# A change to a kernel

A Trainium2 kernel in raw Bass. Each change is traced through the code before it is run; then its result is given, and at the end why.

## The inputs

From the reference program:

~~~python
D_MODEL = 1024
BATCH = 1
SEQ = 512
DEPTH = 1
CTX_LEN = 256
GRID_W = 64
EPS = 1e-6
HEAD_DIM = 64
ROPE_THETA = 10000.0
ATT_HEADS = 8
ATT_KV_HEADS = 2
ATT_GROUP = ATT_HEADS // ATT_KV_HEADS
WINDOW = 128
ATT_BLOCK = 128
ATT_Q_W = ATT_HEADS * HEAD_DIM
ATT_KV_W = ATT_KV_HEADS * HEAD_DIM
SSM_HEADS = 8
SSM_HEAD_DIM = 64
SSM_INNER = SSM_HEADS * SSM_HEAD_DIM
SSM_GROUPS = 2
SSM_STATE = 64
SSM_CONV = 3
SSM_CHUNK = 128
SSM_BC_W = SSM_GROUPS * SSM_STATE
SSM_XBC_W = SSM_INNER + 2 * SSM_BC_W
DT_MIN = 0.001
DT_MAX = 0.1
FNET_GROUPS = 8
FNET_GROUP_DIM = 64
FNET_WIDTH = FNET_GROUPS * FNET_GROUP_DIM
SCONV_WIDTH = 512
SCONV_K = 3
N_BRANCHES = 4
BRANCH_W = 512
IN_SIZES = (ATT_Q_W, ATT_KV_W, ATT_KV_W, SSM_INNER, SSM_XBC_W, 2 * SSM_HEADS, FNET_WIDTH, 3 * SCONV_WIDTH)
IN_PROJ_W = sum(IN_SIZES)
N_EXPERTS = 32
N_EXPERT_GROUPS = 8
EXPERTS_PER_GROUP = N_EXPERTS // N_EXPERT_GROUPS
TOP_K = 2
D_EXPERT = 512
EXPERT_BLOCK = 128
~~~

The reference program's inputs, by name, type and shape:

~~~text
x: float32 [1, 512, 1024]
c: float32 [1, 1024]
ctx: float32 [1, 256, 1024]
c_ctx: float32 [1024]
norm1_w: float32 [1, 1024]
norm2_w: float32 [1, 1024]
w_ada: float32 [1, 1024, 6144]
b_ada: float32 [1, 6144]
w_in: float32 [1, 1024, 4112]
attn_sink: float32 [1, 8]
ssm_conv_w: float32 [1, 3, 768]
ssm_conv_b: float32 [1, 768]
ssm_dt_bias: float32 [1, 2, 8]
ssm_a_log: float32 [1, 2, 8]
ssm_d: float32 [1, 8]
ssm_norm_w: float32 [1, 512]
sconv_w: float32 [1, 3, 512]
w_gate: float32 [1, 1024, 4096]
b_gate: float32 [1, 4096]
w_branch: float32 [1, 4, 512, 1024]
w_o: float32 [1, 1024, 1024]
w_router: float32 [1024, 32]
router_bias: float32 [32]
moe_w1: float32 [1, 32, 1024, 512]
moe_w3: float32 [1, 32, 1024, 512]
moe_w2: float32 [1, 32, 512, 1024]
final_norm_w: float32 [1024]
~~~

## The kernel

This version passes the check below. Parts that the changes do not touch are left out, as marked.

~~~python
from contextlib import ExitStack
import numpy as np
import concourse.bass as bass
from concourse import mybir
F32 = mybir.dt.float32
FR = mybir.dt.float32r
I32 = mybir.dt.int32
U32 = mybir.dt.uint32
ALU = mybir.AluOpType
ACT = mybir.ActivationFunctionType
AX = mybir.AxisListType
P = 128
D, KD = 1024, 8
S, NCH = 512, 4
SC, NCC = 256, 2
EPS = 1e-6
NEG = -1.0e30
HD = 64
NE, NG, EPG = 32, 8, 4
BLK = 128
SLOTS = 3
MAXH = 2 * S // (BLK // 2 + 1)
MAXU = SLOTS * MAXH
UNIT = 4096
TILE = 1024
RING, HI_RING = 5, 3
ROUNDS = MAXU // SLOTS
HALF = BLK // 2
NTAB = 2 * (MAXU + 4)
UM = 3 * NTAB
UM_N = UM + 3
VD = P + 16
C_ID, C_LE, C_GE, C_LT, C_GT, C_ONE, C_PERM, C_BD, C_MASK = 0, 128, 256, 384, 512, 640, 768, 896, 1152
C_N = C_MASK + 7 * 128
Q_G1, Q_G2, Q_GF, Q_BADA, Q_BG, Q_CW, Q_CB, Q_SW, Q_SN, Q_C, Q_EPS, Q_EPS4, Q_ZERO, Q_IOTA, Q_DUMP, Q_DST = (
    0, 8, 16, 24, 72, 104, 122, 128, 140, 144, 160, 161, 162, 163, 164, 165)
Q_N = 173
R_DTB, R_ALOG, R_D, R_SINK, R_RB, R_IE, R_IG, R_IB, R_IH = 0, 16, 32, 40, 48, 80, 112, 120, 248
R_N = 376
MIX_ORDER = (3, 2, 0, 1)
def timeline():
    t = [("mr", 0), ("mr", 1), ("ssq",), ("mr", 2), ("ssqc",), ("mr", 3), ("mod", 0)]
    t += [("v",), ("vc",), ("dt",)]
    macc = 0
    def tile(*jobs):
        nonlocal t, macc
        t += [*jobs, ("macc", macc)]
        if macc > 4 and macc % 4 == 1:
            t += [("mod", macc // 4)]
        macc += 1
    for m in range(6):
        tile(("xbc", m), ("xbcc", m))
    tile(("k",), ("kc",))
    for m in range(4):
        tile(("fu", m), *([("rot", 0)] if m == 0 else []))
    t += [("dec",)]
    for m in range(4):
        tile(("q", m), *([("rot", m)] if m else []))
    for m in range(4):
        tile(("cg", m), *([("rot", 4)] if m == 0 else []))
        tile(("sx", m))
        tile(("bg", m))
    for i in range(4):
        tile(("zk", i))
    t += [("macc", 31)] + [("z", c) for c in range(NCH)]
    t += [("xtr", c) for c in (4, 5, 0, 1, 2, 3)] + [("btr", 0), ("btr", 1), ("mod", 8)]
    att_step = 0
    def attention():
        nonlocal att_step
        h, att_step = att_step, att_step + 1
        even = h % 2 == 0
        return ([("O", h // 2 - 2)] * (even and h >= 4) + [("T", h - 2)] * (2 <= h < 34) + [("S", h // 2)] * (even and h < 32))
    t += [("V", 0), ("V", 1), ("F", 0)] + attention() + [("V", 2), ("F", 1)] + attention()
    t += [("V", 3), ("F", 2)] + attention() + [("F", 3)] + attention()
    ssm = [("st", d, k) for k in range(5) for d in range(2)]
    for c in range(NCH):
        for g in range(2):
            ssm += [("G", c, g), ("seg", c, g, 0), ("seg", c, g, 1), ("yoff", c, g), ("y", c, g)]
    ssm += [("ynorm",)] + [None] * 3 + [("ytr", c) for c in range(NCH)]
    point = 0
    def side():
        nonlocal point
        point += 1
        if point % 2 == 1 and att_step < 35:
            return attention()
        if ssm and (point % 2 == 0 or point % 4 == 3 or len(ssm) < 5):
            return [x for x in [ssm.pop(0)] if x]
        return []
    for i, n in enumerate(MIX_ORDER):
        if i == 3:
            t += [x for x in ssm if x]
            ssm = []
        for d in range(8):
            t += [("gate", n, d)] + side() + side() + [("proj", n, d)] + side() + side()
    for d in range(8):
        t += [("wo", d)] + ([("sw",)] if d == 1 else []) + ([("rtk", d - 2)] if d > 1 else [])
    t += [("rtk", 6), ("ssq2",), ("rtk", 7), ("rt",)] + [("h2tr", c) for c in range(NCH)] + [("cnt",), ("bexp",), ("tab",)]
    return t
def tile_of(s):
    k = s[0]
    if k in ("xbc", "xbcc"):
        return "xbc", s[1]
    if k in ("k", "kc"):
        return (k[0],)
    if k in ("fu", "q", "cg", "sx", "bg", "zk", "gate", "wo", "macc"):
        return s
    if k == "proj":
        return "branch", s[1], s[2] // 2
    return None
def is_split(x):
    return x[0] not in ("macc", "branch")
def tile_order():
    steps, order, first, last = timeline(), [], {}, {}
    for i, s in enumerate(steps):
        x = tile_of(s)
        if x is not None:
            if x not in last:
                order.append(x)
                first[x] = i
            last[x] = s
    cut = [x for x in order if is_split(x)]
    need = dict(first)
    for i, x in enumerate(cut):
        need[x] = first[cut[i - 2]] - 0.5 if i > 1 else 0
    soonest = len(steps)
    for x in reversed(order):
        if x[0] != "macc":
            soonest = need[x] = min(need[x], soonest)
    return sorted(order, key=lambda x: need[x]), last
ROT3 = {"xbc", "xbcc", "k", "kc", "v", "vc", "fu", "q", "rot", "cg", "sx", "bg", "wo"}
def bank_plan(steps):
    used, plan, rot = {}, {}, 0
    for s in steps:
        k = s[0]
        if k in ROT3:
            b = rot % 3
            rot += 1
        elif k in ("gate", "proj", "O"):
            b = ("gate", "proj", "O").index(k)
        elif k == "S":
            b = 3
        elif k == "sw":
            b = 5
        elif k == "h2tr":
            b = 3 + s[1] % 2 * 2
        elif k in ("V", "T"):
            b = 5
        elif k in ("xtr", "btr", "F", "ytr"):
            b = 3 + s[1] % 2 * 4
        elif k in ("G", "y") and s[1] >= 2:
            b = 3
        elif k == "seg" and s[1] >= 2 and s[3]:
            b = 5
        elif k == "ssq2" or s == ("mod", 0):
            b = 0
        elif k == "ssqc":
            b = 1
        elif k == "ssq":
            b = 3
        elif k in ("ynorm", "macc", "zk", "rtk", "dt"):
            continue
        elif k == "mr":
            b = 4 + s[1]
        elif k == "z":
            b = 3 + s[1]
        elif k == "rt":
            b = 7
        elif k == "cnt":
            b = 2
        elif k == "tab":
            b = 2
        else:
            b = 7
        used[b] = used.get(b, 0) + 1
        plan[s] = (b, used[b])
        if k == "S" and len(head(2 * s[1])[3]) > 4:
            used[2] = used.get(2, 0) + 1
            plan["S5", s[1]] = (2, used[2])
    return plan
def head(h):
    blk, g, j = h // 8, h % 2, h // 2 % 4
    if blk == 0:
        return blk, g, j, [0, 1, 4, 5], 3 * P
    keys = [4, 5] + [c for c in (blk - 1, blk, blk + 1) if c < NCH]
    return blk, g, j, keys, 0
def hd_index(h):
    return h % 2 * 4 + h // 2 % 4
def chunk_cols(c):
    return c * P if c < NCH else S + 2 + (c - NCH) * P
class Tally:
    def __init__(self, eng):
        self.eng, self.count, self.last = eng, {}, None
    def __call__(self, sem, value=None):
        n = self.count.get(sem.name, 0) + 1 if value is None else value
        self.count[sem.name] = n
        self.last = (sem, n)
        return sem, 1
    def settle(self):
        if self.last:
            self.eng.wait_ge(*self.last)
            self.last = None
def build(nc, xT, ctxT, adaw, stream, consts, cossin, dft, cols, rows, wv, wrt, umap, wa, wb, w2, h2d, ybuf, outT):
    ctx = ExitStack()
    BASE = 16512
    def at(name, off, shape, dt=F32):
        return nc.alloc_sbuf_tensor_at(name, shape, dt, offset=BASE + off)
    ring = at("ring", 0, [P, RING, TILE])
    ring_lo = at("ring_lo", 0, [P, RING, TILE], FR)
    ring_hi = at("ring_hi", RING * TILE * 4, [P, HI_RING, TILE], FR)
    Hhi = at("Hhi", 32768, [P, KD, S], FR)
    Hlo = at("Hlo", 177344, [P, KD, S], FR)
    ada = [at(f"ada{i}", o, [P, UNIT]) for i, o in enumerate((32768, 73728, 90112, 177344))]
    modrow = at("modrow", 110784, [2, 4, S])
    ada_ring = at("ada_ring", 149696, [P, 2, TILE])
    Hx = at("Hx", 141504, [P, KD, S])
    hcx = at("hcx", 157888, [P, KD, SC])
    hchi = at("hchi", 118976, [P, KD, SC], FR)
    hclo = at("hclo", 49152, [P, KD, SC], FR)
    mhi = at("mhi", 110784, [P, KD, S], FR)
    mlo = at("mlo", 49152, [P, KD, S], FR)
    dftm = at("dftm", 49152, [P, 2, NCH, S])
    merged = at("merged", 49152, [P, KD, S])
    sq = at("sq", 49152, [P, 12, S])
    ropet = at("ropet", 65536, [P, 4, S])
    V = at("V", 65536, [P, 2, NCH * 256])
    E = at("E", 65536, [P, 2, S])
    Am = at("Am", 65536 + 4096, [P, 2, S])
    pads = at("pads", 73728, [P, 2, 772])
    acc = at("acc", 73728 + 6176, [P, 2, 772])
    th = at("th", 73728 + 12352, [P, 2, 772])
    sc = at("sc", 73728, [P, 3, 640])
    gth = at("gth", 73728 + 10240, [P, S])
    xdd = at("xdd", 73728 + 12288, [P, S])
    ytmp = at("ytmp", 73728 + 14336, [P, 3, 256])
    amx = at("amx", 73728 + 17408, [P, 32, 8])
    xbcT = at("xbcT", 92288, [P, 6, 770])
    prevS = at("prevS", 92288, [P, 2, NCH, 256])
    tmpS = at("tmpS", 92288 + 8192, [P, 2, 256])
    Gm = at("Gm", 92288 + 10240, [P, 2, P])
    uT = at("uT", 110784, [P, NCH, S])
    attT = at("attT", 118976, [P, 4, S])
    qT = at("qT", 127168, [P, 4, S])
    dts = at("dts", 127168, [P, 8, 96])
    WV = at("WV", 130240, [P, KD, VD])
    ssmT = at("ssmT", 127168, [P, 4, S])
    kT = at("kT", 135360, [P, S])
    kcT = at("kcT", 137408, [P, SC])
    vt = at("vt", 138432, [P, 6, P])
    scT = at("scT", 141504, [P, 4, S])
    zs = at("zs", 149696, [P, NCH, S])
    xs = at("xs", 157888, [P, 6, S])
    btm = at("btm", 157888 + 12288, [P, 6, P])
    cs = at("cs", 173248, [P, 2, S])
    xd = at("xd", 173248, [P, 2, S])
    H = at("H", 177344, [P, KD, S])
    CT = at("CT", 193728, [P, C_N])
    o = 193728 + C_N * 4
    def up(n):
        return (n + 31) // 32 * 32
    QC = at("QC", o, [P, Q_N]); o += up(Q_N * 4)
    RW = at("RW", o, [P, R_N]); o += up(R_N * 4)
    rsx = at("rsx", o, [P, S]); macc = [at("macc0", o, [P, S]), at("macc1", 170176, [P, S])]; mtmp = at("mtmp", o, [P, S]); o += up(2048)
    mods = at("mods", o, [P, 48, 2]); o += up(384)
    A1 = at("A1", o, [P, KD, 2]); o += up(64)
    half = at("half", o, [P, 56]); o += up(224)
    sil = at("sil", o, [P, 16]); o += up(64)
    dtv = at("dtv", o, [P, 6, 16]); o += up(384)
    dta = at("dta", o, [P, 6, 16]); o += up(384)
    ea = at("ea", o, [P, 16]); o += up(64)
    dec = at("dec", o, [P, 6, 48]); o += up(1152)
    wdd = at("wdd", o, [P, 6, 16]); o += up(384)
    cds = at("cds", o, [P, 6, 2, 4]); o += up(192)
    sqw = at("sqw", o, [P, 1]); o += 32
    yst = at("yst", o, [P, 12]); o += up(64)
    rsc = at("rsc", o, [P, SC])
    PT = [at("PT0", 73728 + 7680, [P, 640]), at("PT1", o, [P, 640])]; o += 2560
    assert o <= 229368 - BASE, o
    ering = at("ering", 0, [P, SLOTS, 3, UNIT])
    sqs = at("sqs", 32768, [P, KD, S])
    hA = at("hA", 81920, [P, KD, S])
    h2t = at("h2t", 114688, [P, NCH, D])
    m0 = SLOTS * 3 * UNIT * 4
    WR = at("WR", m0, [P, KD, NE]); m0 += 1024
    um = at("um", m0, [P, UM_N]); m0 += up(UM_N * 4)
    ru = at("ru", m0, [P, 2]); m0 += 32
    vrow = at("vrow", m0, [P, 2, NTAB]); m0 += up(2 * NTAB * 4)
    swk = at("swk", m0, [P, KD, NE]); g16 = at("g16", m0, [P, 4, NCH, 16]); m0 += 1024
    swv = at("swv", m0, [P, NE]); m0 += 128
    rst = at("rst", m0, [P, 2, NCH]); m0 += 32
    lg = at("lg", m0, [P, NCH, NE]); m0 += 512
    both = at("both", m0, [P, 2, NCH, NE]); sel = at("sel", m0, [P, NCH, NE]); m0 += 512
    selm = at("selm", m0, [P, NCH, NE]); m0 += 512
    oh = at("oh", m0, [P, 2, NCH, NE]); m0 += 1024
    asg = at("asg", m0, [P, NCH, NE]); m0 += 512
    w32 = at("w32", m0, [P, NCH, NE]); m0 += 512
    w32b = at("w32b", m0, [P, NCH, NE]); m0 += 512
    g8 = at("g8", m0, [P, 6, NCH, 8]); m0 += 768
    sml = at("sml", m0, [P, 16, NCH]); m0 += 256
    cnt = at("cnt", m0, [P, 4, NE]); m0 += 512
    ucat = at("ucat", m0, [P, 4, 2 * NE]); m0 += 1024
    slotf = at("slotf", m0, [P, 2, NCH]); m0 += 32
    wts = at("wts", m0, [P, 2, NCH]); m0 += 32
    bex = at("bex", m0, [P, 2 * NE]); m0 += 256
    bec = at("bec", m0, [P, 2]); m0 += 32
    brow = at("brow", m0, [1, P], I32); m0 += 512
    nbk = at("nbk", m0, [1, 2], I32); m0 += 32
    bpf = at("bpf", m0, [P, 4, 8]); m0 += 128
    bpi = at("bpi", m0, [P, 2, 8], I32); m0 += 64
    tabd = at("tabd", m0, [P, NTAB], U32); m0 += up(NTAB * 4)
    tabt = at("tabt", m0, [P, NTAB], U32); m0 += up(NTAB * 4)
    idx = at("idx", m0, [P, 4], U32); m0 += 32
    xr = [at(f"xr{h}", m0 + 2048 * h, [P, S]) for h in range(2)]; m0 += 4096
    pa = at("pa", m0, [P, NCH + 1, NE])
    onep = at("onep", m0 + 2048, [P, 8, BLK]); oneb = at("oneb", m0 + 6144, [P, 8, NTAB])
    xs_ = [at(f"xs_{h}", m0 + 2048 * h, [P, S]) for h in range(2)]; m0 += 4096
    ysb = [at(f"ysb{h}", m0 + 2048 * h, [P, S]) for h in range(2)]; m0 += 4096
    sg = [at(f"sg{h}", m0 + 1024 * h, [P, S // 2]) for h in range(2)]; m0 += 2048
    at_ = [at(f"at_{h}", m0 + 1024 * h, [P, S // 2]) for h in range(2)]; m0 += 2048
    assert m0 <= 177344, m0
    gat = at("gat", 0, [P, 2, NCH, D])
    fin = at("fin", 32768, [P, NCH, D])
    sq3 = at("sq3", 49152, [P, KD, S])
    x2 = at("x2", 98304, [P, KD, S])
    rs2 = at("rs2", 114688, [P, S])
    psum = ctx.enter_context(nc.psum_tensor("psum", [P, 8, 512], F32))
    def bk(b, n=1):
        return psum[:, b:b + n, :].rearrange("p b n -> p (b n)")
    steps = timeline()
    plan = bank_plan(steps)
    full = [ctx.enter_context(nc.semaphore(f"bank_full{i}")) for i in range(8)]
    empty = [ctx.enter_context(nc.semaphore(f"bank_read{i}")) for i in range(8)]
    def sem(name):
        return ctx.enter_context(nc.semaphore(name))
    x_in, c_in, const_in, cs_in, dft_in, small_in = map(sem, "x_in c_in const_in cs_in dft_in small_in".split())
    tile_in = [sem(f"tile_in{i}") for i in range(RING)]
    ada_tile = [sem(f"ada_tile{i}") for i in range(2)]
    ada_in = [sem(f"ada_in{i}") for i in range(4)]
    hi_ready, lo_ready, hhi_ready, hlo_ready, zk_done, mhi_ready, mlo_ready = map(
        sem, "hi_ready lo_ready hhi_ready hlo_ready zk_done mhi_ready mlo_ready".split())
    wv_in, macc_ready, sum_ready = sem("wv_in"), sem("macc_ready"), sem("sum_ready")
    x_again, wr_in, um_in = sem("x_again"), sem("wr_in"), sem("um_in")
    dve_c, act_c, pool_c = sem("dve_chain"), sem("act_chain"), sem("pool_chain")
    sq_ready, silu_e, sil_ready = map(sem, "sq_ready silu_e sil_ready".split())
    hm_ready, h_ready, padz = map(sem, "hm_ready h_ready padz".split())
    conv_done, tanh_done, xbc_ready, rope_ready = map(sem, "conv_done tanh_done xbc_ready rope_ready".split())
    dt_abs, dt_exp, dta_ready, ea_ready, wdd_ready, cds_ready = map(sem, "dt_abs dt_exp dta_ready ea_ready wdd_ready cds_ready".split())
    z_tanh, sc_ready = sem("z_tanh"), sem("sc_ready")
    smax_ready, exp_done, prob_ready = sem("smax_ready"), sem("exp_done"), sem("prob_ready")
    xdd_ready, am_ready, xd_ready = map(sem, "xdd_ready am_ready xd_ready".split())
    m_ready, gm_ready, y_done, ysq_done, ystd, ynorm_done = map(sem, "m_ready gm_ready y_done ysq_done ystd ynorm_done".split())
    gate_done, merge_done = sem("gate_done"), sem("merge_done")
    xt_full, xs_ready, h_full, sig_ready, a1_done, act_ready = [
        [sem(f"{name}{h}") for h in range(2)] for name in "xt_full xs_ready h_full sig_ready a1_done act_ready".split()]
    at_full, at_ready, y_full, y_read, y_out, xr_in = [
        [sem(f"{name}{h}") for h in range(2)] for name in "at_full at_ready y_full y_read y_out xr_in".split()]
    w13_free, xr_zero, idx_used, gathers_out, rows_home = map(sem, "w13_free xr_zero idx_used gathers_out rows_home".split())
    idx_ready = [sem(f"idx_ready{q}") for q in range(4)]
    w_in = [[sem(f"w_in{j}_{k}") for k in range(3)] for j in range(SLOTS)]
    gat_in, h2_out, tab_ready = [sem(f"gat_in{c}") for c in range(NCH)], sem("h2_out"), sem("tab_ready")
    fin_ready, fT_full, x2_ready, sq3_ready, ssq3_full, std3, out_ready, out_done, lg_ready, slot_ready = map(
        sem, "fin_ready fT_full x2_ready sq3_ready ssq3_full std3 out_ready out_done lg_ready slot_ready".split())
    sq2_ready, ha_ready, sum2_ready, half_ready = map(sem, "sq2_ready ha_ready sum2_ready half_ready".split())
    sq7_ready, swk_ready, rst_ready = map(sem, "sq7_ready swk_ready rst_ready".split())
    rexp, asg_ready, pa_ready, bex_ready, oneb_ready, route_done = map(
        sem, "rexp asg_ready pa_ready bex_ready oneb_ready route_done".split())
    order, last_use = tile_order()
    raw_index = {}
    for x in order:
        same = sum((y[0] == "macc") == (x[0] == "macc") for y in raw_index)
        raw_index[x] = same
    split_tiles = [x for x in order if is_split(x)]
    split_index = {x: i for i, x in enumerate(split_tiles)}
    split_at = {}
    for s_ in timeline():
        x_ = tile_of(s_)
        if x_ in split_index and x_ not in [tile_of(q_) for q_ in split_at]:
            if split_index[x_] + 2 < len(split_tiles):
                split_at[s_] = split_index[x_] + 2
    def place(x):
        return ada_ring[:, raw_index[x] % 2, :] if x[0] == "macc" else ring[:, raw_index[x] % RING, :]
    def hi_place(x):
        return ring_hi[:, split_index[x] % HI_RING, :]
    def lo_place(x):
        return ring_lo[:, raw_index[x] % RING, :]
    def arrived(eng, x):
        n = 2 if x[0] == "macc" else RING
        i = raw_index[x]
        eng.wait_ge((ada_tile if x[0] == "macc" else tile_in)[i % n], 16 * (i // n + 1))
    def released(eng, x):
        s = last_use[x]
        if s[0] == "macc":
            eng.wait_ge(macc_ready, s[1] + 1)
        elif s[0] == "zk" and s[1] < 3:
            eng.wait_ge(zk_done, s[1] + 1)
        else:
            job_full(eng, ("z", 3) if s[0] == "zk" else s)
    def job_full(eng, s):
        b, n = plan[s]
        eng.wait_ge(full[b], n)
    def job_read(eng, s):
        b, n = plan[s]
        eng.wait_ge(empty[b], n)
    def claim(eng, s):
        b, n = plan[s]
        if n > 1:
            eng.wait_ge(empty[b], n - 1)
        return b
# ... lines 408 to 413 left out
    def _(sp):
# ... lines 415 to 425 left out
        for i, x in enumerate(order):
            ada_side = x[0] == "macc"
            before, n = rings[ada_side], 2 if ada_side else RING
            if len(before) >= n:
                released(sp, before[-n])
            elif ada_side:
# ... lines 432 to 435 left out
            sp.dma_start(place(x), stream[i]).then_inc((ada_tile if ada_side else tile_in)[j], 16)
            if x == ("wo", 2):
                job_full(sp, ("gate", MIX_ORDER[-1], 7))
                job_full(sp, ("proj", MIX_ORDER[-1], 7))
                sp.dma_start(WR[:, :, :], wrt).then_inc(wr_in, 16)
                sp.dma_start(um[:, :], umap).then_inc(um_in, 16)
# ... lines 442 to 480 left out
    def _(pe):
        def mm(out, lhsT, rhs, start, stop):
            return nc.tensor.matmul(out, lhsT, rhs, start=start, stop=stop)
        ID = CT[:, C_ID:C_ID + P]
        def three(out, w_hi, w_lo, h_hi, h_lo, start, stop):
            mm(out, w_hi, h_hi, start, False)
            mm(out, w_hi, h_lo, False, False)
            return mm(out, w_lo, h_hi, False, stop)
        def to_columns(u):
            job_read(pe, ("mr", u))
            if u == 0:
                pe.wait_ge(const_in, 16)
            for j in range(4):
                o = (4 * u + j) * 2
                ins = mm(bk(0)[:, o:o + 2], modrow[:, u, j * P:j * P + P], CT[0:2, C_ID:C_ID + 2], True, True)
            return ins
        def split_there(x):
            pe.wait_ge(hi_ready, split_index[x] + 1)
            pe.wait_ge(lo_ready, split_index[x] + 1)
        def project(s, cols, x, ctx_side):
            b = claim(pe, s)
            hi, lo = hi_place(x), lo_place(x)
            h_hi, h_lo = (hchi, hclo) if ctx_side else (Hhi, Hlo)
            for k in range(KD):
                ins = three(bk(b)[:, 0:cols], hi[:, k * P:k * P + P], lo[:, k * P:k * P + P], h_hi[:, k, :], h_lo[:, k, :],
                            k == 0, k == KD - 1)
            return ins.then_inc(full[b], 1)
        for s in steps:
            k0 = s[0]
            if k0 in ("ssq", "ssqc"):
# ... lines 511 to 519 left out
                ins.then_inc(full[b], 1)
            elif k0 == "mod" and s[1]:
                b = claim(pe, s)
                pe.wait_ge(macc_ready, 4 * s[1])
# ... lines 524 to 629 left out
            elif k0 == "G":
# ... lines 631 to 633 left out
                mm(bk(b)[:, 0:P], xbcT[g * 64:g * 64 + 64, 4, o:o + P], xbcT[g * 64:g * 64 + 64, 5, o:o + P],
                   True, True).then_inc(full[b], 1)
            elif k0 == "seg":
                c, g, d = s[1:]
                b = claim(pe, s)
# ... lines 639 to 687 left out
            elif k0 == "T":
                h = s[1]
                b = claim(pe, s)
                pe.wait_ge(prob_ready, h + 1)
                if h % 2 and ("S5", (h + 1) // 2) in plan:
                    job_read(pe, ("S5", (h + 1) // 2))
                for i in range(len(head(h)[3])):
                    ins = nc.tensor.transpose(bk(b, 2)[:, i * P:i * P + P], sc[:, h % 3, i * P:i * P + P], ID)
                ins.then_inc(full[b], 1)
            elif k0 == "O":
# ... lines 698 to 703 left out
                for i, c in enumerate(keys):
                    for g in range(2):
                        ins = mm(bk(b)[g * 64:g * 64 + 64, 0:P], vt[:, c, g * 64:g * 64 + 64], PT[g][:, i * P:i * P + P],
                                 i == 0, i == len(keys) - 1)
                ins.then_inc(full[b], 1)
            elif k0 == "gate":
                split_there(s)
                project(s, S, s, False)
            elif k0 == "proj":
# ... lines 713 to 716 left out
                if d % 2 == 0:
                    arrived(pe, tile_of(s))
                src = {3: scT, 2: uT, 0: attT, 1: ssmT}[n]
                for k in range(4):
                    o = k * 256 + d % 2 * P
                    ins = mm(bk(b), place(tile_of(s))[:, o:o + P], src[:, k, :], k == 0, k == 3)
                ins.then_inc(full[b], 1)
            elif k0 == "wo":
                d = s[1]
                b = claim(pe, s)
                split_there(s)
                hi, lo = hi_place(s), lo_place(s)
                for k in range(KD):
                    if d == 0:
                        pe.wait_ge(mhi_ready, k + 1)
                        pe.wait_ge(mlo_ready, k + 1)
                    ins = three(bk(b), hi[:, k * P:k * P + P], lo[:, k * P:k * P + P], mhi[:, k, :], mlo[:, k, :],
                                k == 0, k == KD - 1)
                ins.then_inc(full[b], 1)
# ... lines 736 to 743 left out
            elif k0 == "sw":
                b = claim(pe, s)
                pe.wait_ge(swk_ready, 1)
                for k in range(KD):
                    ins = mm(bk(b)[:, 0:NE], CT[:, C_ONE:C_ONE + P], swk[:, k, :], k == 0, k == KD - 1)
                ins.then_inc(full[b], 1)
            elif k0 == "rtk":
# ... lines 751 to 787 left out
        XT, HB, AT, YB = [bk(0), bk(1)], [bk(2), bk(3)], [bk(4), bk(5)], [bk(6), bk(7)]
        def tokens_in(h, count):
            pe.wait_ge(xr_in[h], 16 * count)
            for q in range(4):
                ins = nc.tensor.transpose(XT[h][:, q * P:q * P + P], xr[h][:, q * P:q * P + P], ID)
            ins.then_inc(xt_full[h], 1)
        def up_and_gate(h, j, count, arrived_at):
            pe.wait_ge(xs_ready[h], count)
            for k in range(KD):
                if k % 4 == 0:
                    pe.wait_ge(w_in[j][k // 4], arrived_at)
                o = k % 4 * P + k // 4 * HALF
                for c in range(2):
                    w = (k % 4 * 2 + c) * S
                    ins = mm(HB[h][c * HALF:c * HALF + HALF, :], xs_[h][:, o:o + HALF], ering[:, j, k // 4, w:w + S],
                             k == 0, k == KD - 1)
            ins.then_inc(h_full[h], 1)
        def act_turn(h, count):
            pe.wait_ge(act_ready[h], count)
            for q in range(2):
                ins = nc.tensor.transpose(AT[h][:, q * P:q * P + P], sg[h][:, q * P:q * P + P], ID)
            ins.then_inc(at_full[h], 1)
        def down(h, j, count, arrived_at):
# ... lines 811 to 813 left out
            for f in range(4):
                o = f % 2 * P + f // 2 * HALF
                for c in range(2):
                    w = f * D + c * S
                    ins = mm(YB[h][c * HALF:c * HALF + HALF, :], at_[h][:, o:o + HALF], ering[:, j, 2, w:w + S],
                             f == 0, f == 3)
                    if h == 0 and f + c == 0:
                        ins.then_inc(w13_free, 1)
            ins.then_inc(y_full[h], 1)
# ... lines 823 to 865 left out
    def _(act):
        t = Tally(act)
        def A(out, in_, f, **kw):
            return nc.scalar.activation(out, in_, f, **kw)
# ... lines 870 to 878 left out
        def split_hi(i):
            x = split_tiles[i]
            arrived(act, x)
            if i >= HI_RING:
                released(act, split_tiles[i - HI_RING])
            A(hi_place(x), place(x), ACT.Copy).then_inc(*t(hi_ready))
            t.settle()
        for s in steps:
# ... lines 887 to 911 left out
            elif k0 in ("xbc", "xbcc"):
                m = s[1]
                b, _n = plan[s]
                if k0 == "xbc" and m >= 2:
                    act.wait_ge(conv_done, m - 1)
                if s == ("xbc", 0):
# ... lines 918 to 991 left out
            elif k0 == "S":
                for h in (2 * s[1], 2 * s[1] + 1):
                    t.settle()
                    W = len(head(h)[3]) * P
# ... lines 996 to 1000 left out
            elif k0 == "T":
                h = s[1]
                b, _n = plan[s]
                W = len(head(h)[3]) * P
# ... lines 1005 to 1009 left out
                A(PT[h % 2][:, 0:W], bk(b, 2)[:, 0:W], ACT.Copy).then_inc(*t(empty[b], plan[s][1]))
            elif k0 == "seg":
                c, g, d = s[1:]
                b, _n = plan[s]
# ... lines 1014 to 1026 left out
            elif k0 == "gate":
                n, d = s[1:]
                b, _n = plan[s]
                job_full(act, s)
                i = MIX_ORDER.index(n) * 8 + d
                if i:
                    job_read(act, ("proj", MIX_ORDER[(i - 1) // 8], (i - 1) % 8))
                else:
                    job_read(act, ("z", 3))
                    act.wait_ge(half_ready, 1)
                A(gth[:, :], bk(b), ACT.Tanh, scale=0.5, bias=half[:, n * 8 + d:n * 8 + d + 1]).then_inc(*t(empty[b], plan[s][1]))
            elif k0 == "proj" and s[1] == MIX_ORDER[-1]:
                k = s[2]
                act.wait_ge(merge_done, 3 * KD + k + 1)
                A(mhi[:, k, :], merged[:, k, :], ACT.Copy).then_inc(*t(mhi_ready))
            elif k0 == "wo":
                d = s[1]
                job_read(act, s)
# ... lines 1045 to 1067 left out
        HB, AT, YB = [bk(2), bk(3)], [bk(4), bk(5)], [bk(6), bk(7)]
        def sigma(h, count):
            act.wait_ge(h_full[h], count)
            A(sg[h][:, :], HB[h][:, 0:S // 2], ACT.Sigmoid).then_inc(sig_ready[h], 1)
        def act_columns(h, count):
            act.wait_ge(at_full[h], count)
            A(at_[h][:, :], AT[h][:, 0:S // 2], ACT.Copy).then_inc(at_ready[h], 1)
        def rows_out(h, count, full_at):
            act.wait_ge(y_full[h], full_at)
            act.wait_ge(y_out[h], 16 * count)
            A(ysb[h][:, :], YB[h], ACT.Copy).then_inc(y_read[h], 1)
# ... lines 1079 to 1105 left out
    def _(v):
        t = Tally(v)
        V_ = nc.vector
        def link(ins):
            ins.then_inc(*t(dve_c))
            t.settle()
        def TT(out, a, b, op):
            return V_.tensor_tensor(out, a, b, op)
# ... lines 1114 to 1119 left out
        def merge_lo(k):
            v.wait_ge(mhi_ready, k + 1)
            TT(mlo[:, k, :], merged[:, k, :], mhi[:, k, :].bitcast(F32), ALU.subtract).then_inc(*t(mlo_ready))
        def split_lo(i):
            x = split_tiles[i]
            v.wait_ge(hi_ready, i + 1)
            TT(lo_place(x), place(x), hi_place(x).bitcast(F32), ALU.subtract).then_inc(*t(lo_ready))
            t.settle()
        def conv(x, w, a, n):
            link(V_.scalar_tensor_tensor(a, x[:, 1:1 + n], w[1], a, ALU.mult, ALU.add))
            return V_.scalar_tensor_tensor(a, x[:, 2:2 + n], w[2], a, ALU.mult, ALU.add)
        def xbc_finish(m):
            v.wait_ge(tanh_done, m + 1)
            V_.scalar_tensor_tensor(xbcT[:, m, :], th[:, m % 2, 0:770], 1.0, acc[:, m % 2, 0:770], ALU.add,
                                    ALU.mult).then_inc(*t(xbc_ready))
        def norm_probs(h):
            W = len(head(h)[3]) * P
            v.wait_ge(exp_done, 2 * h + 2)
            link(TT(amx[:, h, 4:5], amx[:, h, 2:3], amx[:, h, 3:4], ALU.add))
            link(V_.reciprocal(amx[:, h, 5:6], amx[:, h, 4:5]))
            V_.tensor_scalar(sc[:, h % 3, 0:W], sc[:, h % 3, 0:W], amx[:, h, 5:6], None, ALU.mult).then_inc(*t(prob_ready))
        def hb(ap, n):
            return ap.unsqueeze(2).to_broadcast([P, ap.shape[1], n])
# ... lines 1143 to 1151 left out
        for s in steps:
# ... lines 1153 to 1164 left out
            elif k0 == "sw":
                v.wait_ge(wr_in, 16)
                TT(swk[:, :, :], WR[:, :, :], hb(mods[:, 24:32, 0], NE), ALU.mult).then_inc(*t(swk_ready))
                job_full(v, s)
                V_.tensor_copy(swv[:, :], bk(b)[:, 0:NE]).then_inc(*t(empty[b], plan[s][1]))
            elif s == ("mod", 0):
                job_full(v, s)
# ... lines 1172 to 1193 left out
            elif k0 == "macc":
                j = s[1]
                if j >= 8 and j % 4 == 0:
                    job_full(v, ("mod", j // 4 - 1))
                acc_ = macc[(j // 4 + 1) % 2][:, :]
# ... lines 1199 to 1225 left out
            elif k0 == "dt":
                job_read(v, ("v",))
                job_read(v, ("vc",))
                T_ = [dts[:, i, :] for i in range(8)]
# ... lines 1230 to 1286 left out
            elif k0 == "S":
                p = s[1]
                keys, mo = head(2 * p)[3:]
                W = len(keys) * P
# ... lines 1291 to 1310 left out
            elif k0 == "T":
                h = s[1]
                for q in ([0, 1] if h == 0 else [h + 1, h + 2] if h % 2 and h < 31 else []):
                    norm_probs(q)
                    t.settle()
# ... lines 1316 to 1335 left out
            elif k0 == "G":
# ... lines 1337 to 1341 left out
                TT(Gm[:, 1, :], bk(b)[:, 0:P], CT[:, C_GE:C_GE + P], ALU.mult).then_inc(*t(empty[b], plan[s][1]))
            elif k0 == "seg":
                c, g, d = s[1:]
                job_read(v, ("G", c, g))
# ... lines 1346 to 1373 left out
            elif k0 == "ytr":
                c = s[1]
                job_full(v, s)
                TT(ssmT[:, :, c * P:c * P + P], bk(b).rearrange("p (m n) -> p m n", m=4),
                   hb(QC[:, Q_SN:Q_SN + 4], P), ALU.mult).then_inc(*t(empty[b], plan[s][1]))
            elif k0 == "proj":
                n, d = s[1:]
                job_full(v, s)
                job_read(v, ("gate", n, d))
                first = n == MIX_ORDER[0]
                V_.scalar_tensor_tensor(merged[:, d, :] if first else mtmp[:, :], gth[:, :], 1.0, bk(b), ALU.add,
                                        ALU.mult).then_inc(*t(empty[b], plan[s][1]))
                if first:
                    V_.memset(yst[:, 0:1], 0.0).then_inc(*t(merge_done))
                else:
                    job_read(v, s)
                    TT(merged[:, d, :], merged[:, d, :], mtmp[:, :], ALU.add).then_inc(*t(merge_done))
                if n == MIX_ORDER[-1] and d:
                    merge_lo(d - 1)
            elif k0 == "wo":
                d = s[1]
                if d == 0:
# ... lines 1396 to 1411 left out
            elif k0 == "rt":
                job_full(v, s)
                TT(lg[:, :, :], psum[:, 4:8, 0:NE], hb(rst[:, 1, :], NE), ALU.mult).then_inc(*t(empty[b], plan[s][1]))
                job_read(v, s)
                link(TT(lg[:, :, :], lg[:, :, :], swv[:, :].unsqueeze(1).to_broadcast([P, NCH, NE]), ALU.add))
                V_.tensor_scalar(lg[:, :, :].rearrange("p c n -> p (c n)"), lg[:, :, :].rearrange("p c n -> p (c n)"),
                                 -87.0, None, ALU.max).then_inc(*t(lg_ready))
# ... lines 1419 to 1422 left out
                p2 = sel[:, :, :].rearrange("p c (h t) -> p c h t", t=2)
                link(TT(g16[:, 0], p2[:, :, :, 0], p2[:, :, :, 1], ALU.max))
                link(TT(g16[:, 1], p2[:, :, :, 0], p2[:, :, :, 1], ALU.min))
                hi = g16[:, 0].rearrange("p c (g t) -> p c g t", t=2)
                lo = g16[:, 1].rearrange("p c (g t) -> p c g t", t=2)
                link(TT(g8[:, 0], hi[:, :, :, 0], hi[:, :, :, 1], ALU.max))
                link(TT(g8[:, 1], hi[:, :, :, 0], hi[:, :, :, 1], ALU.min))
# ... lines 1430 to 1432 left out
                def first_max(out, x, iota, tmp, sm):
                    n = x.shape[2]
                    link(V_.tensor_reduce(sm, x, AX.X, ALU.max))
                    link(TT(tmp, x, sm.unsqueeze(2).to_broadcast([P, NCH, n]), ALU.is_equal))
                    link(V_.scalar_tensor_tensor(tmp, tmp, -1000.0, iota.unsqueeze(1).to_broadcast([P, NCH, n]),
                                                 ALU.mult, ALU.add))
                    link(V_.tensor_reduce(sm, tmp, AX.X, ALU.min))
                    link(TT(out, tmp, sm.unsqueeze(2).to_broadcast([P, NCH, n]), ALU.is_equal))
# ... lines 1441 to 1444 left out
                def flat(x):
                    return x.rearrange("p c g -> p (c g)").unsqueeze(2).to_broadcast([P, NCH * 8, 4])
# ... lines 1447 to 1457 left out
            elif k0 == "cnt":
                job_full(v, s)
                C = cnt
# ... lines 1461 to 1480 left out
                def each(x):
                    return x.unsqueeze(1).to_broadcast([P, NCH, NE])
# ... lines 1483 to 1494 left out
                def over_experts(x):
                    link(TT(both[:, :, :, :], oh[:, :, :, :], x.unsqueeze(1).to_broadcast([P, 2, NCH, NE]), ALU.mult))
                    return both[:, :, :, :].rearrange("p k c n -> p (k c) n")
# ... lines 1498 to 1518 left out
                link(V_.tensor_scalar(tabd[:, :], bk(b)[:, 0:NTAB], QC[:, Q_DUMP:Q_DUMP + 1], None, ALU.add))
                V_.tensor_scalar(tabt[:, :], tabd[:, :], 4 * S + 2 * S - 1, None, ALU.bitwise_and).then_inc(*t(slot_ready))
        XT, HB = [bk(0), bk(1)], [bk(2), bk(3)]
        def token_columns(h, count):
            v.wait_ge(xt_full[h], count)
            TT(xs_[h][:, :].rearrange("p (q a n) -> p q a n", q=4, a=2), XT[h].rearrange("p (q a n) -> p q a n", q=4, a=2),
               mods[:, 24:32, 0].rearrange("p (a q) -> p q a", q=4).unsqueeze(3).to_broadcast([P, 4, 2, HALF]),
               ALU.add).then_inc(xs_ready[h], 1)
        def silu_times(h, count):
            v.wait_ge(sig_ready[h], count)
            TT(sg[h][:, :], sg[h][:, :], HB[h][:, 0:S // 2], ALU.mult).then_inc(a1_done[h], 1)
            v.wait_ge(a1_done[h], count)
            TT(sg[h][:, :], sg[h][:, :], HB[h][:, S // 2:S], ALU.mult).then_inc(act_ready[h], 1)
        token_columns(0, 1)
        silu_times(0, 1)
        token_columns(1, 1)
        token_columns(0, 2)
        v.wait_ge(route_done, 3)
        nh = v.value_load(nbk[0:1, 0:1], min_val=0, max_val=MAXU)
        n = v.value_load(nbk[0:1, 1:2], min_val=1, max_val=MAXU)
        with v.Fori(0, ROUNDS) as i:
            for j in range(SLOTS):
                u = i * SLOTS + j
                if j == 0:
                    with v.If(i < nh):
                        silu_times(1, i + 1)
                        token_columns(1, i + 2)
                with v.If(u + 1 < n):
                    silu_times(0, u + 2)
                    token_columns(0, u + 3)
        for c in range(NCH):
            v.wait_ge(gat_in[c], 16)
            link(V_.tensor_scalar(fin[:, c, :], gat[:, 0, c, :], wts[:, 0, c:c + 1], None, ALU.mult))
            V_.scalar_tensor_tensor(fin[:, c, :], gat[:, 1, c, :], wts[:, 1, c:c + 1], fin[:, c, :], ALU.mult,
                                    ALU.add).then_inc(fin_ready, 1)
        for k in range(KD):
            v.wait_ge(fT_full, k + 1)
            V_.scalar_tensor_tensor(x2[:, k, :], bk(k % 2), mods[:, 40 + k, 0:1], H[:, k, :], ALU.mult,
                                    ALU.add).then_inc(x2_ready, 1)
        v.wait_ge(std3, 1)
        link(V_.reciprocal(rs2[:, :], rs2[:, :]))
        for k in range(KD):
            if k == 0:
                v.wait_ge(sq3_ready, KD)
            V_.scalar_tensor_tensor(x2[:, k, :], x2[:, k, :], QC[:, Q_GF + k:Q_GF + k + 1], rs2[:, :], ALU.mult,
                                    ALU.mult).then_inc(out_ready, 1)
    @block.gpsimd
    def _(g_):
        t = Tally(g_)
        G_ = nc.gpsimd
        def hb(ap, n):
            return ap.unsqueeze(2).to_broadcast([P, ap.shape[1], n])
        seg_i = 0
        for s in steps:
            k0 = s[0]
            t.settle()
            if k0 == "st":
                d, k = s[1:]
                c = st_chunk[d][k]
                if s == ("st", 0, 0):
                    g_.wait_ge(wdd_ready, 1)
                    job_read(g_, ("z", 3))
                else:
                    job_full(g_, st_prev[s])
                job_read(g_, ("xtr", c))
                G_.tensor_tensor(xdd[:, :].rearrange("p (h n) -> p h n", h=8),
                                 xs[:, c, :].rearrange("p (h n) -> p h n", h=8),
                                 hb(wdd[:, c, d * 8:d * 8 + 8], HD), ALU.mult).then_inc(*t(xdd_ready))
            elif k0 == "seg":
                c, g, d = s[1:]
                if (c, g) == (0, 0):
                    job_full(g_, ("F", 3))
                    g_.wait_ge(rope_ready, 5)
                else:
                    job_full(g_, ("seg", (2 * c + g - 1) // 2, (2 * c + g - 1) % 2, d))
                m = C_LE if d == 0 else C_GE
                G_.tensor_tensor(Am[:, d, :].rearrange("p (h n) -> p h n", h=4),
                                 CT[:, m:m + P].unsqueeze(1).to_broadcast([P, 4, P]),
                                 hb(dta[:, c, d * 8 + g * 4:d * 8 + g * 4 + 4], P), ALU.mult).then_inc(*t(am_ready))
                if g == 0:
                    if c:
                        job_full(g_, ("y", c - 1, 1))
                    G_.tensor_tensor(xd[:, d, :].rearrange("p (h n) -> p h n", h=8),
                                     xs[:, c, :].rearrange("p (h n) -> p h n", h=8),
                                     hb(dtv[:, c, d * 8:d * 8 + 8], HD), ALU.mult).then_inc(*t(xd_ready))
        g_.wait_ge(merge_done, 32)
        for h in range(2):
            G_.memset(xr[h][:, :], 0.0).then_inc(*t(xr_zero))
        t.settle()
        token_half = h2d.rearrange("s (a n) -> (s a) n", a=2)
        row_half = ybuf.rearrange("s (a n) -> (s a) n", a=2)
        def gather_at(h, at_rows):
            g_.sem_inc(idx_used, 1)
            G_.indirect_dma_start(out=xr[h][:, :], out_offset=None, in_=token_half,
                                  in_offset=bass.IndirectOffsetOnAxis(ap=at_rows, axis=0),
                                  bounds_check=2 * S - 1, oob_is_err=False).then_inc(xr_in[h], 16)
        def gather(h, col, count):
            G_.tensor_copy(idx[:, h:h + 1], tabt[:, col]).then_inc(idx_ready[h], 1)
            g_.wait_ge(idx_ready[h], count - 1)
            gather_at(h, idx[:, h:h + 1])
        def scatter(h, rows_):
            g_.sem_inc(idx_used, 1)
            G_.indirect_dma_start(out=row_half, in_=rows_[:, :], in_offset=None,
                                  out_offset=bass.IndirectOffsetOnAxis(ap=idx[:, 2 + h:3 + h], axis=0),
                                  bounds_check=4 * S - 1, oob_is_err=False).then_inc(y_out[h], 16)
        def rows_home_at(h, col, count):
            g_.wait_ge(y_read[h], count)
            G_.tensor_copy(idx[:, 2 + h:3 + h], tabd[:, col]).then_inc(idx_ready[2 + h], 1)
            g_.wait_ge(idx_ready[2 + h], count)
            scatter(h, ysb[h])
        for h in range(2):
            G_.tensor_copy(idx[:, 2 + h:3 + h], QC[:, Q_DUMP:Q_DUMP + 1]).then_inc(idx_ready[2 + h], 1)
            g_.wait_ge(idx_ready[2 + h], 1)
            scatter(h, xr[h])
        for h in range(2):
            g_.wait_ge(y_out[h], 16)
        g_.wait_ge(slot_ready, 1)
        g_.wait_ge(h2_out, 16 * NCH)
        for h in range(2):
            gather_at(h, tabt[:, h:h + 1])
        g_.sem_inc(gathers_out, 1)
        for h in range(2):
            g_.wait_ge(xt_full[h], 1)
            gather(h, (slice(2, 3), slice(2 * SLOTS + 1, 2 * SLOTS + 2))[h], 2)
        g_.wait_ge(xt_full[0], 2)
        gather(0, slice(4, 5), 3)
        g_.wait_ge(route_done, 3)
        nh = g_.value_load(nbk[0:1, 0:1], min_val=0, max_val=MAXU)
        n = g_.value_load(nbk[0:1, 1:2], min_val=1, max_val=MAXU)
        with g_.Fori(0, ROUNDS) as i:
            for j in range(SLOTS):
                u = i * SLOTS + j
                with g_.If(u < n):
                    if j == 0:
                        with g_.If(i < nh):
                            g_.wait_ge(xt_full[1], i + 2)
                            gather(1, bass.ds(i * (2 * SLOTS) + 4 * SLOTS + 1, 1), i + 3)
                    with g_.If(u + 1 < n):
                        g_.wait_ge(xt_full[0], u + 3)
                        gather(0, bass.ds(u * 2 + 6, 1), u + 4)
                    if j == 0:
                        with g_.If(i < nh):
                            rows_home_at(1, bass.ds(i * (2 * SLOTS) + 1, 1), i + 2)
                    rows_home_at(0, bass.ds(u * 2, 1), u + 2)
    ctx.close()
def constants():
    p, f = np.arange(P)[:, None], np.arange(P)[None, :]
    perm = np.zeros((P, P))
    for m in range(P):
        if m % HD < HD // 2:
            perm[m + HD // 2, m] = -1.0
        else:
            perm[m - HD // 2, m] = 1.0
    same = p // HD == f // HD
    w = 2 * np.pi * ((p % HD) * (f % HD) % HD) / HD
    prev = np.where(f >= p, 0.0, NEG)
    nxt = np.where(f <= p, 0.0, NEG)
    z = np.zeros((P, P))
    pack = [np.eye(P), p <= f, p >= f, p < f, p > f, np.ones((P, P)), perm, same * np.cos(w), same * np.sin(w),
            z, z, prev, z, nxt, z, z]
    consts = np.concatenate([np.asarray(x, np.float32) for x in pack], axis=1)
    t = np.arange(S)
    ang = 2 * np.pi * (t[:, None] * t[None, :] % S) / S
    nrm = 1.0 / np.sqrt(S * HD)
    dft = np.stack([np.cos(ang) * nrm, -np.sin(ang) * nrm]).astype(np.float32)
    dft = np.ascontiguousarray(dft.reshape(2, NCH, P, S).transpose(2, 0, 1, 3))
    pairs = HD // 4
    inv = np.float32(10000.0) ** (-np.arange(pairs, dtype=np.float32) / np.float32(pairs))
    row, col = (t // 64).astype(np.float32), (t % 64).astype(np.float32)
    a = np.concatenate([row[:, None] * inv, col[:, None] * inv], axis=1).astype(np.float32).T
    a = a[np.arange(P) % 32]
    cossin = np.ascontiguousarray(np.stack([np.cos(a), np.sin(a)], axis=1).astype(np.float32))
    return consts, cossin, dft
def kernel(**inputs):
# ... lines 1693 to 1697 left out
    def chan(x, n):
        return x.reshape(n, P, -1).transpose(1, 0, 2)
# ... lines 1700 to 1705 left out
    in_tiles = {"xbc": xbc, "k": k, "fu": fu, "q": q, "z": z}
    wo, wg = a["w_o"][0], a["w_gate"][0]
    def units(w):
        n = w.shape[1] // S
        return w.reshape(KD, P, n, S).transpose(2, 1, 0, 3).reshape(n, P, UNIT)
    ada = units(a["w_ada"][0])
    def tile(x):
# ... lines 1713 to 1722 left out
        if kind == "gate":
            w, m = wg, x[1] * KD + x[2]
        elif kind == "wo":
            w, m = wo, x[1]
        elif kind in ("bg", "cg", "sx"):
            w, m = su, ("bg", "cg", "sx").index(kind) * 4 + x[1]
        else:
            w, m = in_tiles[kind], x[1] if len(x) > 1 else 0
        return chan(w[:, m * P:m * P + P], KD).reshape(P, TILE)
    stream = _np.stack([tile(x) for x in tile_order()[0]])
    def col(x):
        return x.reshape(-1, P).T
# ... lines 1735 to 1749 left out
        _np.zeros((P, 1), _np.float32), _np.arange(P, dtype=_np.float32)[:, None],
# ... lines 1751 to 1764 left out
    aps = {k[3:]: nc.dram_tensor(k, list(v.shape), _mybir.dt.from_np(v.dtype), kind="ExternalInput").ap()
           for k, v in ins.items()}
    aps["ybuf"] = nc.dram_tensor("expert_rows", [2 * S, D], _mybir.dt.float32, kind="Internal").ap()
    aps["h2d"] = nc.dram_tensor("token_rows", [S, D], _mybir.dt.float32, kind="Internal").ap()
    aps["outT"] = nc.dram_tensor("outT", [P, KD, S], _mybir.dt.float32, kind="ExternalOutput").ap()
# ... lines 1770 to 1774 left out
~~~

## The check

Each version is built for the chip and then run in the instruction-level simulator with its race detector on. The run must end, and the outputs must be finite and agree with the reference within bounds. A version can fail by a data race, a semaphore race, a deadlock, NaN or inf, wrong values, a read of memory that it has not written, or a refusal by the build. The simulator fills memory that was never written with NaN and refuses most reads of bytes that still belong to an earlier tile.

## Change 1, to the kernel above

~~~diff
--- before.py
+++ after.py
@@ -37,7 +37,7 @@
 Q_N = 173
 R_DTB, R_ALOG, R_D, R_SINK, R_RB, R_IE, R_IG, R_IB, R_IH = 0, 16, 32, 40, 48, 80, 112, 120, 248
 R_N = 376
-MIX_ORDER = (3, 2, 0, 1)
+MIX_ORDER = (3, 2, 1, 0)
 def timeline():
     t = [("mr", 0), ("mr", 1), ("ssq",), ("mr", 2), ("ssqc",), ("mr", 3), ("mod", 0)]
     t += [("v",), ("vc",), ("dt",)]
@@ -81,15 +81,17 @@
     def side():
         nonlocal point
         point += 1
-        if point % 2 == 1 and att_step < 35:
-            return attention()
-        if ssm and (point % 2 == 0 or point % 4 == 3 or len(ssm) < 5):
-            return [x for x in [ssm.pop(0)] if x]
-        return []
+        out = [ssm.pop(0)] if ssm else []
+        if att_step < 35 and (point % 5 == 1 if point <= 64 else point % 3):
+            out += attention()
+        return [x for x in out if x]
     for i, n in enumerate(MIX_ORDER):
-        if i == 3:
+        if i == 2:
             t += [x for x in ssm if x]
             ssm = []
+        if i == 3:
+            while att_step < 35:
+                t += attention()
         for d in range(8):
             t += [("gate", n, d)] + side() + side() + [("proj", n, d)] + side() + side()
     for d in range(8):
@@ -147,10 +149,6 @@
             b = 5
         elif k in ("xtr", "btr", "F", "ytr"):
             b = 3 + s[1] % 2 * 4
-        elif k in ("G", "y") and s[1] >= 2:
-            b = 3
-        elif k == "seg" and s[1] >= 2 and s[3]:
-            b = 5
         elif k == "ssq2" or s == ("mod", 0):
             b = 0
         elif k == "ssqc":
@@ -216,7 +214,7 @@
     hcx = at("hcx", 157888, [P, KD, SC])
     hchi = at("hchi", 118976, [P, KD, SC], FR)
     hclo = at("hclo", 49152, [P, KD, SC], FR)
-    mhi = at("mhi", 110784, [P, KD, S], FR)
+    mhi = at("mhi", 149696, [P, KD, S], FR)
     mlo = at("mlo", 49152, [P, KD, S], FR)
     dftm = at("dftm", 49152, [P, 2, NCH, S])
     merged = at("merged", 49152, [P, KD, S])
@@ -242,7 +240,7 @@
     qT = at("qT", 127168, [P, 4, S])
     dts = at("dts", 127168, [P, 8, 96])
     WV = at("WV", 130240, [P, KD, VD])
-    ssmT = at("ssmT", 127168, [P, 4, S])
+    ssmT = at("ssmT", 157888, [P, 4, S])
     kT = at("kT", 135360, [P, S])
     kcT = at("kcT", 137408, [P, SC])
     vt = at("vt", 138432, [P, 6, P])
@@ -284,8 +282,8 @@
     um = at("um", m0, [P, UM_N]); m0 += up(UM_N * 4)
     ru = at("ru", m0, [P, 2]); m0 += 32
     vrow = at("vrow", m0, [P, 2, NTAB]); m0 += up(2 * NTAB * 4)
-    swk = at("swk", m0, [P, KD, NE]); g16 = at("g16", m0, [P, 4, NCH, 16]); m0 += 1024
-    swv = at("swv", m0, [P, NE]); m0 += 128
+    swk = at("swk", 98304, [P, KD, NE]); g16 = at("g16", m0, [P, 4, NCH, 16]); m0 += 1024
+    swv = at("swv", 99328, [P, NE])
     rst = at("rst", m0, [P, 2, NCH]); m0 += 32
     lg = at("lg", m0, [P, NCH, NE]); m0 += 512
     both = at("both", m0, [P, 2, NCH, NE]); sel = at("sel", m0, [P, NCH, NE]); m0 += 512
@@ -1601,7 +1599,7 @@
                     G_.tensor_tensor(xd[:, d, :].rearrange("p (h n) -> p h n", h=8),
                                      xs[:, c, :].rearrange("p (h n) -> p h n", h=8),
                                      hb(dtv[:, c, d * 8:d * 8 + 8], HD), ALU.mult).then_inc(*t(xd_ready))
-        g_.wait_ge(merge_done, 32)
+        job_full(g_, ("wo", KD - 1))
         for h in range(2):
             G_.memset(xr[h][:, :], 0.0).then_inc(*t(xr_zero))
         t.settle()
~~~

### Trace

1. The diff, hunk by hunk.
   - `MIX_ORDER` becomes (3, 2, 1, 0), so the SSM branch is mixed third and attention last.
   - `side()` pops one SSM job per point and adds attention at chosen points. The flushes move to i == 2 (SSM) and i == 3 (attention).
   - `bank_plan` drops the bank 3 and bank 5 cases of G, y and seg, which fall to bank 7.
   - `mhi` moves from 110784 to 149696 and `ssmT` from 127168 to 157888.
   - `swk` moves to 98304 and `swv` to 99328. The later tail buffers shift down by 128 bytes.
   - Pool waits for ("wo", 7) to be full instead of `merge_done` 32 before its `xr` memsets.

2. Job counts. `ssm` has 10 st + 40 (G, seg, seg, yoff, y over 4 chunks and 2 groups) + ynorm + 3 None + 4 ytr = 58 entries. One is popped per point and a branch has 32 points. ytr 3 is therefore popped at point 58, inside the second branch. The i == 2 flush is empty, and all ytr jobs precede ("proj", 1, 0).

3. Attention counts. `att_step` is 4 before mixing. Points 1, 6, ..., 61 give 13 steps, so 17. Points 65 to 96 without the multiples of 3 offer 21, and 18 are needed to reach 35. Step 34 emits O 15 in the third branch, so every O job precedes ("proj", 0, 0). Inside `attention()` the sequence is unchanged: step h emits O(h/2-2), T(h-2), S(h/2). No job is lost or repeated.

4. Could an in-order engine wait on a later step? DVE at T with odd h waits through `norm_probs` for heads h+1 and h+2. Their S is at step h+1 and T(h) at step h+2, so the wait points backward. `Pool` at st waits for wdd, z 3, the matching xtr and the previous st, all earlier. ACT at a gate waits for the previous proj, named through `MIX_ORDER[(i - 1) // 8]`, also earlier. No printed wait forms a cycle.

5. Bank 7. G, both segs, yoff and y of c = 2, 3 now run as those of c = 0, 1 already did. `claim` makes PE wait for `empty[b]` at n-1, so increments from ACT and DVE on one bank stay in sequence. T spans banks 5 and 6 through `bk(b, 2)`, and its W reaches 640. Bank 6 is also used by mr 2 and z 3 before mixing. ytr alternates banks 3 and 7 and now shares bank 3 with S, again through `claim`. PSUM collisions between engines count by bank and quadrant, as the Trainium skill's PSUM page says, and this sequence keeps users of one bank apart.

6. `sw` on bank 5 now follows T 31 instead of a seg. Its plan number is recomputed and `claim` waits for T 31's read, which also covers bank 6. The last printed user of bank 7 before the router is ytr 3. The waits of rtk are left out.

7. `mhi` occupies 149696 to 166080. It covers `zs` (149696 to 157888) and the new `ssmT` (157888 to 166080). ACT writes `mhi[k]` after `merge_done` 24+k+1. That value needs ("proj", 0, k) from PE, which issues after the eight ("proj", 1, d) that read `ssmT`. The Trainium skill's TensorE page says matmuls complete in program order, so those reads are over. `zs` was consumed before ("proj", 1, 0). `attT` at 118976 is no longer under `mhi`, as attention being last requires.

8. `ssmT` over `xs` (157888 to 170176). ytr 0 writes columns 0:128 of all four 2048-byte rows, touching xs chunks 0 to 3. Pool's reads of `xs` for `xd` finish before y(3, g), and ynorm follows. Could ytr take its input from `xs`, so that ytr 0 spoils ytr 1? The source of the ytr transpose is left out. The silu(z) buffer `zs` is the other natural home for y, and this stays open.

9. Does `mhi` meet the tail buffers? `WR` is 147456 to 148480. NTAB = 98, so UM_N = 297 and `um` takes 1216 bytes, ending at 149696, exactly where `mhi` begins. Both are loaded at ("wo", 2), while `mhi` is live, without overlap. `scT` ends at 149696 and was read in the first branch. `ru`, `vrow`, `rst`, `lg` and `xr` do lie from 149696 upward. The `xr` memset now waits for ("wo", 7) full, after the last `mhi` read. `lg` is written at rt, after wo 7. Some wo lines of DVE are left out.

10. `swk` (98304 to 99328) and `swv` (to 99456) lie past `hA`, which ends at 98304, and inside the old `prevS` (92288 to 100480). DVE writes `swk` after `wr_in` 16, whose DMA SP issues after the last proj is full, so PE's `prevS` reads are over. The slot 2 part of `ering` starts at 98304 as well. `swk` is read by the sw matmul before wo 2, but `swv` is read by DVE at rt, after wo 7. Could the weight DMA arrive before that? Its gate is left out. If SP fills the slots in order, the load over `hA` must first wait for h2tr. That job writes banks 3 and up, where rt reads 4 to 7, so it follows rt's first read. An earlier gate at wo 7 alone would be a race.

11. `yst[:, 0:1]` is memset by DVE at each ("proj", 3, d) for `merge_done`. The earlier schedule popped SSM on even points: y(0,0) at point 30, before proj (3,7), and y(0,1) at point 40. Now y(0,0) falls at point 15 and y(0,1) at point 20, with memsets still due. ynorm falls at point 51, after the first branch has ended at 32. If the sums of squares are taken at ynorm, nothing is lost; if taken at y(c,1), column 0 would be spoiled. The earlier schedule already had a memset after y(0,0), which excludes a column 0 written there. The semaphore group `ysq_done`, `ystd`, `ynorm_done` and the three-None gap after ynorm suggest the former.

12. `mtmp` and `gth` are untouched in use. `ssq2`, cnt and tab keep their banks. The new Pool wait is on a semaphore only PE increments, at a value fixed by the plan. The tail only shrinks, so the `m0` assert holds. The host stream follows `tile_order()`, so tile data move with the order.

13. Weighing. Every printed overlap closes: `mhi` over `ssmT` by `act.wait_ge(merge_done, 3 * KD + k + 1)`, and `xr` by `job_full(g_, ("wo", KD - 1))`. The riskiest new access is DVE's read of `swv` at rt under the slot 2 weights, followed by column 0 of `yst`. Neither has a printed line that breaks it, and the address choices match the liveness computed above. A pass is forecast, with a data race as the main alternative.

Verdict before the run: it passes the check (chance of passing: 62 in 100).

### Result

The version passed the check. It also gave the right result on a Trainium2 chip.

## Why change 1 passed

A near version read memory that it had not written, or went out of bounds:

~~~text
RuntimeError: Attempt to read data for sbuf tensor mhi_64 (id: 21) accessed memory that's potentially conflicting with
  - xr0_158 (line 204, 
~~~

From that version to this one:

~~~diff
--- before.py
+++ after.py
@@ -1600,5 +1600,5 @@
                                      xs[:, c, :].rearrange("p (h n) -> p h n", h=8),
                                      hb(dtv[:, c, d * 8:d * 8 + 8], HD), ALU.mult).then_inc(*t(xd_ready))
-        g_.wait_ge(merge_done, 32)
+        job_full(g_, ("wo", KD - 1))
         for h in range(2):
             G_.memset(xr[h][:, :], 0.0).then_inc(*t(xr_zero))
~~~

The easiest place to break was the new home of `mhi`. It now spans bytes 149696 to 166080, and counting `m0` down the tail buffers puts `xr[0]` at 160192 to 162240 and `xr[1]` up to 164288, inside rows 5 to 7 of `mhi`. Pool clears both with `G_.memset(xr[h][:, :], 0.0)`.

The near version differs only in the wait before that clear, `g_.wait_ge(merge_done, 32)`. That count says DVE has finished `merged`. It does not cover ACT's copy into row 7 of `mhi` or DVE's `merge_lo` of rows 6 and 7, which may still be pending, nor the `wo` matmuls that read all of `mhi`. Its message names a read of `mhi` conflicting with `xr0`. It does not name the reader, likely a `wo` matmul or `merge_lo`.

In the passing version, `job_full(g_, ("wo", KD - 1))` waits for the last `wo` matmul. The Trainium skill's TensorE page has matmuls complete in program order, so all eight jobs are done. `wo` 0 itself waits for `mhi_ready` and `mlo_ready` up to 8, which covers ACT and DVE. In the kernel before the change `mhi` ended at 127168, far below `xr`, so `merge_done` was enough.

The deciding rule comes from the code: a buffer may be overwritten only after its last reader.

The trace in hindsight. Step 9 decided it: it put `xr` inside `mhi` and closed the overlap with the new Pool wait; step 13 cites the same line.

Step 10 is not borne out by the printed lines in "That job writes banks 3 and up, where rt reads 4 to 7, so it follows rt's first read". The plan books `h2tr` on banks 3 and 5, of which `rt` reads bank 5, but it books `rt` on bank 7, so `claim` on bank 5 waits for `sw`, not `rt`; a wait for `rt` would have to stand in a left-out line. The `swv` read is also `rt`'s second operation, so its first read would not cover it.

Steps 8, 10 and 11 rested on left-out lines: the ytr source, the weight DMA gate, and the first write of `yst`. The pass leaves no fault seen there in the simulator, and the chip gave the right result; which lines order them stays unprinted.

To carry over. When a change moves a live buffer under others first written later, compute both byte ranges and check that each new writer waits for the buffer's last reader, not merely for the event that produced its source data.
